# Dense pass of the expert sweep: moving the coefficient products and their high/low splits one tile further ahead of the matmuls

A Trainium2 kernel in raw Bass, reviewed for correctness before it was run.

## The reference

~~~python
import jax
import jax.numpy as jnp
from jax import lax
import numpy as np
D_MODEL = 1024
BATCH = 1
SEQ = 1024
DEPTH = 1
MIX_WIDTH = D_MODEL
GLA_WIDTH = MIX_WIDTH // 2
POOL_WIDTH = MIX_WIDTH - GLA_WIDTH
GLA_HEADS = 4
GLA_DV = GLA_WIDTH // GLA_HEADS
GLA_DK = GLA_DV // 2
GLA_KEY_WIDTH = GLA_HEADS * GLA_DK
GLA_GATE_RANK = 16
GLA_TAU = 16.0
GLA_CHUNK = 64
POOL_WINDOWS = (2, 4, 8, 16)
POOL_GROUPS = len(POOL_WINDOWS)
POOL_GROUP_WIDTH = POOL_WIDTH // POOL_GROUPS
PEER_HEADS = 8
PEER_NKEYS = 128
PEER_EXPERTS = PEER_NKEYS * PEER_NKEYS
PEER_QDIM = 256
PEER_HALF = PEER_QDIM // 2
PEER_TOPK = 16
PEER_TOKEN_BLOCK = 128
N_MOD = 6
EPS = 1e-6
IN_SIZES = (GLA_KEY_WIDTH, GLA_KEY_WIDTH, GLA_WIDTH, GLA_WIDTH, GLA_GATE_RANK, GLA_GATE_RANK, POOL_WIDTH)
IN_COLS = sum(IN_SIZES)
IN_SPLITS = tuple(int(s) for s in np.cumsum(IN_SIZES)[:-1])
kernel_name = "hybrid_gla_pool_peer_encoder_layer"
def rmsnorm(x, g):
    xf = x.astype(jnp.float32)
    y = xf * lax.rsqrt(jnp.mean(xf * xf, axis=-1, keepdims=True) + EPS)
    return (y * g.astype(jnp.float32)).astype(x.dtype)
def gla_chunked(q, k, v, log_a, strict):
    B, H, S, dk = q.shape
    dv = v.shape[-1]
    C = GLA_CHUNK
    n = S // C
    qc = q.reshape(B, H, n, C, dk).astype(jnp.float32)
    kc = k.reshape(B, H, n, C, dk).astype(jnp.float32)
    vc = v.reshape(B, H, n, C, dv).astype(jnp.float32)
    b = jnp.cumsum(log_a.reshape(B, H, n, C, dk), axis=3)
    b_last = b[:, :, :, -1:, :]
    q_dec = qc * jnp.exp(b)
    k_inv = kc * jnp.exp(-b)
    k_end = kc * jnp.exp(b_last - b)
    scores = jnp.einsum('bhnid,bhnjd->bhnij', q_dec, k_inv)
    mask = jnp.tril(jnp.ones((C, C), dtype=bool), k=-1 if strict else 0)
    scores = jnp.where(mask, scores, 0.0)
    o_intra = jnp.einsum('bhnij,bhnjv->bhniv', scores, vc)
    u = jnp.einsum('bhnjd,bhnjv->bhndv', k_end, vc)
    gamma = jnp.exp(b_last[:, :, :, 0, :])
    def step(state, inp):
        g_n, u_n = inp
        return g_n[..., None] * state + u_n, state
    init = jnp.zeros((B, H, dk, dv), jnp.float32)
    _, s_prev = lax.scan(step, init, (jnp.moveaxis(gamma, 2, 0), jnp.moveaxis(u, 2, 0)))
    s_prev = jnp.moveaxis(s_prev, 0, 2)
    o_inter = jnp.einsum('bhnid,bhndv->bhniv', q_dec, s_prev)
    return (o_intra + o_inter).reshape(B, H, S, dv)
def gla_group(q, k, v, r, af, ab, w_af, b_af, w_ab, b_ab, g_head):
    B, S, _ = q.shape
    def heads(t, d):
        return t.reshape(B, S, GLA_HEADS, d).transpose(0, 2, 1, 3)
    qh = heads(q, GLA_DK) * (GLA_DK ** -0.5)
    kh = heads(k, GLA_DK)
    vh = heads(v, GLA_DV)
    log_af = jax.nn.log_sigmoid((af @ w_af + b_af).astype(jnp.float32)) / GLA_TAU
    log_ab = jax.nn.log_sigmoid((ab @ w_ab + b_ab).astype(jnp.float32)) / GLA_TAU
    o_f = gla_chunked(qh, kh, vh, heads(log_af, GLA_DK), strict=False)
    o_b = jnp.flip(gla_chunked(jnp.flip(qh, 2), jnp.flip(kh, 2), jnp.flip(vh, 2),
                               jnp.flip(heads(log_ab, GLA_DK), 2), strict=True), 2)
    o = jnp.transpose(o_f + o_b, (0, 2, 1, 3)).astype(q.dtype)
    o = rmsnorm(o, g_head.reshape(GLA_HEADS, GLA_DV)).reshape(B, S, GLA_WIDTH)
    return o * jax.nn.silu(r)
def pool_group(p, w_pool, pool_scale):
    B, S, W = p.shape
    pf = p.astype(jnp.float32)
    cs = jnp.concatenate([jnp.zeros((B, 1, W), jnp.float32), jnp.cumsum(pf, axis=1)], axis=1)
    pos = jnp.arange(S)
    outs = []
    for gi, w in enumerate(POOL_WINDOWS):
        sl = slice(gi * POOL_GROUP_WIDTH, (gi + 1) * POOL_GROUP_WIDTH)
        lo = jnp.clip(pos - w // 2, 0, S)
        hi = jnp.clip(pos + w // 2, 0, S)
        seg = cs[:, :, sl]
        total = seg[:, hi] - seg[:, lo]
        count = (hi - lo).astype(jnp.float32)[None, :, None]
        outs.append(total / count - pf[:, :, sl])
    pooled = jnp.stack(outs, axis=2).astype(p.dtype)
    y = jnp.einsum('bsgc,gcd->bsgd', pooled, w_pool)
    return y.reshape(B, S, POOL_WIDTH) * pool_scale
def peer_ffn(h, w_q, sub_keys, u_tab, v_tab):
    B, S, D = h.shape
    T = B * S
    K = PEER_TOPK
    ht = h.reshape(T, D)
    q = (ht @ w_q).reshape(T, PEER_HEADS, 2, PEER_HALF)
    s = jnp.einsum('thpd,hpnd->thpn', q, sub_keys).astype(jnp.float32)
    vals, idx = lax.top_k(s, K)
    cand = vals[:, :, 0, :, None] + vals[:, :, 1, None, :]
    top_s, top_pos = lax.top_k(cand.reshape(T, PEER_HEADS, K * K), K)
    i1 = jnp.take_along_axis(idx[:, :, 0], top_pos // K, axis=-1)
    i2 = jnp.take_along_axis(idx[:, :, 1], top_pos % K, axis=-1)
    experts = (i1 * PEER_NKEYS + i2).reshape(T, PEER_HEADS * K)
    gates = jax.nn.softmax(top_s, axis=-1).reshape(T, PEER_HEADS * K)
    nb = T // PEER_TOKEN_BLOCK
    def block(args):
        xb, eb, gb = args
        a = jax.nn.gelu(jnp.einsum('td,ted->te', xb, u_tab[eb]), approximate=False)
        coeff = (gb * a.astype(jnp.float32)).astype(xb.dtype)
        return jnp.einsum('te,ted->td', coeff, v_tab[eb])
    y = lax.map(block, (ht.reshape(nb, PEER_TOKEN_BLOCK, D),
                        experts.reshape(nb, PEER_TOKEN_BLOCK, PEER_HEADS * K),
                        gates.reshape(nb, PEER_TOKEN_BLOCK, PEER_HEADS * K)))
    return y.reshape(B, S, D)
def setup_inputs(seed: int = 0) -> dict:
    key = jax.random.key(seed)
    ks = jax.random.split(key, 24)
    L, D = DEPTH, D_MODEL
    f32 = jnp.float32
    def nrm(k, shape, scale):
        return jax.random.normal(k, shape, f32) * scale
    def gain(k, shape):
        return 1.0 + 0.01 * jax.random.normal(k, shape, f32)
    return {
        "x": jax.random.normal(ks[0], (BATCH, SEQ, D), f32),
        "c": jax.random.normal(ks[1], (BATCH, D), f32),
        "w_mod": nrm(ks[2], (L, D, N_MOD * D), 0.5 * D ** -0.5),
        "b_mod": nrm(ks[3], (L, N_MOD * D), 0.01),
        "g_pre_mix": gain(ks[4], (L, D)),
        "g_post_mix": gain(ks[5], (L, D)),
        "w_in": nrm(ks[6], (L, D, IN_COLS), D ** -0.5),
        "w_alpha_f": nrm(ks[7], (L, GLA_GATE_RANK, GLA_KEY_WIDTH), GLA_GATE_RANK ** -0.5),
        "b_alpha_f": nrm(ks[8], (L, GLA_KEY_WIDTH), 0.01),
        "w_alpha_b": nrm(ks[9], (L, GLA_GATE_RANK, GLA_KEY_WIDTH), GLA_GATE_RANK ** -0.5),
        "b_alpha_b": nrm(ks[10], (L, GLA_KEY_WIDTH), 0.01),
        "g_gla_head": gain(ks[11], (L, GLA_WIDTH)),
        "w_pool": nrm(ks[12], (L, POOL_GROUPS, POOL_GROUP_WIDTH, POOL_GROUP_WIDTH), POOL_GROUP_WIDTH ** -0.5),
        "pool_scale": gain(ks[13], (L, POOL_WIDTH)),
        "w_out": nrm(ks[14], (L, MIX_WIDTH, D), MIX_WIDTH ** -0.5),
        "g_pre_ffn": gain(ks[15], (L, D)),
        "g_post_ffn": gain(ks[16], (L, D)),
        "w_peer_q": nrm(ks[17], (L, D, PEER_HEADS * PEER_QDIM), D ** -0.5),
        "peer_sub_keys": nrm(ks[18], (L, PEER_HEADS, 2, PEER_NKEYS, PEER_HALF), PEER_HALF ** -0.5),
        "peer_u": nrm(ks[19], (L, PEER_EXPERTS, D), D ** -0.5),
        "peer_v": nrm(ks[20], (L, PEER_EXPERTS, D), PEER_HEADS ** -0.5),
    }
def reference(x, c, w_mod, b_mod, g_pre_mix, g_post_mix, w_in, w_alpha_f, b_alpha_f, w_alpha_b, b_alpha_b,
              g_gla_head, w_pool, pool_scale, w_out, g_pre_ffn, g_post_ffn, w_peer_q, peer_sub_keys,
              peer_u, peer_v):
    cond = jax.nn.silu(c)
    for l in range(DEPTH):
        mod = cond @ w_mod[l] + b_mod[l]
        sh1, sc1, gt1, sh2, sc2, gt2 = [m[:, None, :] for m in jnp.split(mod, N_MOD, axis=-1)]
        h = rmsnorm(x, g_pre_mix[l]) * (1 + sc1) + sh1
        z = h @ w_in[l]
        q, k, v, r, af, ab, p = jnp.split(z, IN_SPLITS, axis=-1)
        o_gla = gla_group(q, k, v, r, af, ab, w_alpha_f[l], b_alpha_f[l], w_alpha_b[l], b_alpha_b[l],
                          g_gla_head[l])
        o_pool = pool_group(p, w_pool[l], pool_scale[l])
        mix = jnp.concatenate([o_gla.astype(x.dtype), o_pool.astype(x.dtype)], axis=-1) @ w_out[l]
        x = x + gt1 * rmsnorm(mix, g_post_mix[l])
        h2 = rmsnorm(x, g_pre_ffn[l]) * (1 + sc2) + sh2
        y = peer_ffn(h2, w_peer_q[l], peer_sub_keys[l], peer_u[l], peer_v[l])
        x = x + gt2 * rmsnorm(y, g_post_ffn[l])
    return x
_drawn_inputs = setup_inputs
def setup_inputs(seed=0):
    import zlib
    import numpy as np
    out = dict(_drawn_inputs(seed))
    spreads = {}
    factors = {'g_pre_mix': 2.835,
     'g_post_mix': 3.119,
     'b_alpha_f': 7.443,
     'b_alpha_b': 6.528,
     'g_gla_head': 4.303,
     'pool_scale': 3.539,
     'g_post_ffn': 8.0}
    for name, (base, spread) in spreads.items():
        noise = np.random.default_rng([zlib.crc32(name.encode()), seed]).standard_normal(out[name].shape)
        drawn = base * np.exp(spread * noise) if base else spread * noise
        out[name] = jnp.asarray(drawn.astype(out[name].dtype))
    for name, factor in factors.items():
        out[name] = (out[name] * factor).astype(out[name].dtype)
    return out
~~~

## The kernel before

This version passed the check below.

Parts that the change does not touch are left out, as marked.

~~~python
from contextlib import ExitStack
import numpy as np
import concourse.bass as bass
from concourse import mybir
F32 = mybir.dt.float32
F32R = mybir.dt.float32r
U32 = mybir.dt.uint32
ALU = mybir.AluOpType
ACT = mybir.ActivationFunctionType
AX = mybir.AxisListType.X
P = 128
D = 1024
S = 1024
KC = D // P
TT = S // P
HALF = 512
N_MOD = 6
EPS = 1e-6
GLA_HEADS, GLA_DK, GLA_DV = 4, 64, 128
PAIRS = GLA_HEADS // 2
CHUNK = 64
NCHUNK = S // CHUNK
TAU = 16.0
RANK = 16
WINDOWS = (2, 4, 8, 16)
PAD = WINDOWS[-1] // 2
HEADS, NKEYS, TOPK = 8, 128, 16
QTILES = 2 * HEADS
LOWEST = -3.0e38
N = NKEYS
CHOSEN = HEADS * TOPK
CAND = TOPK + (TOPK - 1) * TOPK // 2
EARLY = 3
GATHERED = 4
LATE = TT - EARLY
DENSE = TT - GATHERED
DTOK = DENSE * P
HEAD_TILES = EARLY
STAGES = 4
RAWS, SPLITS, GELUS, ACTS, ROWS = 4, 3, 3, 4, 7
TURN = 8
ROUND = 6
TOPK_STAGES = 13
PAIRS_OF_HEADS = HEADS // 2
TOPK_ORDER = (1, 2, 3, 4, 0)
TOPK_TILES = TT - HEAD_TILES
HEADS_STAGES = ((0, 1), (2, 3), (4, 5, 6), (7, 8, 9), (10, 11), (12,))
HEADS_LAST = len(HEADS_STAGES)
STEP_STAGES = ((0, 1), (2,), (3,), (4, 5), (6, 7), (8, 9), (10,), (11,), (12,))
PAIR_STEPS = len(STEP_STAGES)
SOFTMAX_AT = PAIRS_OF_HEADS * PAIR_STEPS
TOPK_FROM, TOPK_PERIOD = 7, 40
BATCH = 8
GTOK = 2 * BATCH
GROUP = 8
GATE_BATCHES = P // BATCH
GATE_STEPS = GATE_BATCHES + 1
GATES_FROM, GATES_EVERY = 46, 3
GATES_BEFORE = lambda m: len([s for s in range(DENSE * GATE_STEPS) if s % GATE_STEPS and GATES_FROM + GATES_EVERY * s < m])
EARLY_BATCHES, EARLY_BLOCKS = GATES_BEFORE(N + 2), (GATES_BEFORE(N) + 1) // 2
DENSE_FROM = GATES_FROM + GATES_EVERY * (DENSE * GATE_STEPS - 1) + 3
DENSE_ORDER = (2, 3, 0, 1)
GATE_PIECES = 2
POOL_ADDS = 2
ROWS_FROM, PICKS, BEATS = 133, 4, 4
ROW_EVERY = (5 / 12, 7 / 12)
PICKS_FROM, PICKS_AHEAD = N + 0.75, 12
LEAD = (1.5, 2.5)
VECS = [("b_mod", N_MOD * KC), ("g_pre_mix", KC), ("g_post_mix", KC), ("b_alpha_f", PAIRS),
        ("b_alpha_b", PAIRS), ("g_gla_head", GLA_HEADS), ("pool_scale", 4), ("g_pre_ffn", KC), ("g_post_ffn", KC)]
VCOL = {}
for _name, _n in VECS:
    VCOL[_name] = (sum(n for _, n in VCOL.values()), _n)
NVEC = sum(n for _, n in VECS)
MOD_TILES = N_MOD * KC
MOD_FIRST = 2 * KC
MOD_AT, MOD_GROUP = (3, 4, 5, 7, 8, 10, 11), 5
QKRP = 12
EXP_AT, SCAN_AT, SCANS_BY = (3, 6), (6, 9), 9
QUERY_TILES = (1, 2)
XN_GROUPS = ((0, 1, 2), (3, 4, 5), (6, 7))
# ... lines 82 to 96 left out
def layer(nc, t_in, out):
    g = Layer(nc, t_in, out)
    with ExitStack() as ctx:
        def sem(name):
            return ctx.enter_context(nc.semaphore(name))
        def small(name, shape, dt=F32):
            return ctx.enter_context(nc.sbuf_tensor(name, shape, dt))
        g.sem = sem
        g.x1_d = nc.dram_tensor("x1_d", (TT, P, D), F32, kind="Internal").ap()
        g.s_d = nc.dram_tensor("s_d", (TOPK_TILES, HEADS // 2, P, 2, 2, NKEYS), F32, kind="Internal").ap()
        g.act_early = nc.dram_tensor("act_early", (NKEYS, P, EARLY * P), F32, kind="Internal").ap()
        g.act_late = nc.dram_tensor("act_late", (NKEYS, P, LATE * P), F32, kind="Internal").ap()
        g.gate_d = nc.dram_tensor("gate_d", (DTOK // GTOK, P, NKEYS, GTOK), F32, kind="Internal").ap()
        g.gate_rows_d = nc.dram_tensor("gate_rows_d", (1, 2 * D), F32, kind="Internal").ap()
# ... lines 111 to 133 left out
        with nc.psum_tensor("mix0", [P, D], F32) as mix0, nc.psum_tensor("mix1", [P, D], F32) as mix1:
# ... lines 135 to 139 left out
def modulation(g):
# ... lines 141 to 151 left out
    def sem(name):
        g.early_sems.append(g.early.enter_context(nc.semaphore(name)))
# ... lines 154 to 168 left out
    g.acc = [g.banks.enter_context(nc.psum_tensor(f"acc{n}", [P, S], F32)) for n in range(2)]
    tp = [g.banks.enter_context(nc.psum_tensor(f"turn{n}", [P, S], F32)) for n in range(2)]
# ... lines 171 to 191 left out
    def scalar(act):
        act.wait_ge(c_in, 16)
        act.activation(g.silu_row[:], g.silu_row[:], ACT.Silu).then_inc(silu_ready, 1)
        squares = 0
        for n, tiles in enumerate(XN_GROUPS):
            for t in tiles[1:]:
                act.wait_ge(x_in[t], 16)
                if squares:
# ... lines 200 to 204 left out
            act.wait_ge(eps_ready, 1)
            cols = slice(tiles[0], tiles[-1] + 1)
            act.activation(g.rstd[:, cols], g.ssq[:, cols], ACT.Sqrt, scale=1.0 / D, bias=g.eps[:]).then_inc(root_ready, 1)
        act.wait_ge(g.w_raw_in[0], 16)
# ... lines 209 to 220 left out
    def vector(dve):
# ... lines 222 to 242 left out
        def normalize(n):
            tiles = XN_GROUPS[n]
            cols = slice(tiles[0], tiles[-1] + 1)
            dve.wait_ge(root_ready, n + 1)
            dve.reciprocal(g.rstd[:, cols], g.rstd[:, cols]).then_inc(rstd_ready, 1)
            dve.wait_ge(rstd_ready, n + 1)
            for t in tiles:
                last = dve.tensor_scalar(x[:, t, :], x[:, t, :], g.rstd[:, t:t + 1], None, ALU.mult)
            last.then_inc(xn_ready, 1)
# ... lines 252 to 275 left out
    def tensor(pe):
        starts = {tiles[0]: n for n, tiles in enumerate(XN_GROUPS)}
        def turn(k):
            if k >= 2:
                pe.wait_ge(hf_ready, k - 1)
                pe.wait_ge(a_hi_ready, k - 1)
            for t in range(TT):
                if k == 0 and t in starts:
                    pe.wait_ge(xn_ready, starts[t] + 1)
                last = pe.transpose(tp[k % 2][:, t * P:(t + 1) * P], x[:, t, k * P:(k + 1) * P], g.ident)
# ... lines 286 to 301 left out
def projections(g):
# ... lines 303 to 328 left out
    POOL_AT = {1: 0, 3: 1, 4: 2, 6: 3}
# ... lines 330 to 333 left out
    VP = KC * HALF // D
# ... lines 335 to 337 left out
    with g.banks, nc.Block() as block:
# ... lines 339 to 343 left out
        def _(sp):
# ... lines 345 to 353 left out
            for n in range(2, QKRP + 1 + VP):
                if n + 2 < QKRP + 1 + VP:
                    sp.wait_ge(lo_ready, n + 1)
                    sp.dma_start(raw[n % 2][:], weight_tile(i, n + 2)).then_inc(raw_in[n % 2], 16)
                if n in MOD_AT and n != MOD_AT[-1]:
                    sp.wait_ge(mod_done, MOD_AT.index(n) + 1)
                    load_columns(MOD_AT.index(n) + 1)
# ... lines 361 to 506 left out
        def _(pe):
# ... lines 508 to 518 left out
            def logit(d, pair):
                if d == 0 and pair == 0:
                    pe.wait_ge(w_alpha_in, 16)
                    pe.wait_ge(tile_out, 1)
# ... lines 523 to 550 left out
END_ORDER = (1, 0)
def attention(g):
# ... lines 553 to 581 left out
    with ExitStack() as banks:
        bank = lambda name: banks.enter_context(nc.psum_tensor(name, [P, 4, P], F32))
        sps = banks.enter_context(nc.psum_tensor("sps", [P, 2, 2, 4, P], F32))
# ... lines 585 to 599 left out
        def _(pe):
# ... lines 601 to 636 left out
            for m in range(TT * PAIRS):
# ... lines 638 to 640 left out
                pe.wait_ge(sc_out, m + 1)
                if pair == 0 and t >= 2:
                    pe.wait_ge(o_out, t - 1)
                if m == 0:
# ... lines 645 to 660 left out
        def _(dve):
# ... lines 662 to 698 left out
            for m in range(TT * PAIRS):
# ... lines 700 to 705 left out
                last.then_inc(sc_out, 1)
                if m > 2 and m % PAIRS == 1:
                    invert(m // PAIRS - 1)
            invert(TT - 1)
# ... lines 710 to 760 left out
MIX_ORDER = (4, 5, 6, 7, 0, 1, 2, 3)
WO_SLOTS, WO_AHEAD = 6, 4
def mix_out(g):
# ... lines 764 to 782 left out
    with ExitStack() as banks:
        otp = [banks.enter_context(nc.psum_tensor(f"otp{n}", [P, KC, P], F32)) for n in range(2)]
# ... lines 785 to 892 left out
        def _(pe):
# ... lines 894 to 919 left out
            for n, t in order:
                k = MIX_ORDER[n]
                if t == 0 and n + 1 in (2, 3):
                    turn_head(n + 1)
                if t == 0:
# ... lines 925 to 1036 left out
    dve.drain()
    dve.tensor_tensor(gates, tops, tops[:, :, 0:1].to_broadcast([P, n, TOPK]), ALU.subtract).then_inc(g.shifted, 1)
def norm_topk(g, dve, gates, n, turn):
    norm = g.norm[:, 0:n]
    dve.wait_ge(g.exps, turn + 1)
    dve.tensor_reduce(norm, gates, AX, ALU.add)
    dve.drain()
    dve.reciprocal(norm, norm)
    dve.drain()
    return dve.tensor_tensor(gates, gates, norm.unsqueeze(2).to_broadcast([P, n, TOPK]), ALU.mult)
def chosen_rows(g, dve, s, chosen):
    dve.scalar_tensor_tensor(g.eidx[:, s, :].rearrange("p (h k) -> p h k", k=TOPK), chosen[:, :, :, 1], float(NKEYS),
                             chosen[:, :, :, 0], ALU.mult, ALU.add)
    dve.drain()
    return dve.tensor_scalar(g.aidx[:, s, :], g.eidx[:, s, :], float((EARLY if s < EARLY else LATE) * P),
                             g.token_col[:, s:s + 1], ALU.mult, ALU.add)
def token_numbers(g, dve):
    dve.scalar_tensor_tensor(g.match[:].rearrange("p a b -> p (a b)")[:, 0:P], g.ident, 1.0, g.iota, ALU.mult, ALU.mult,
                             accum_out=g.token_col[:, 0:1])
    dve.drain()
    for s in range(1, GATHERED):
        dve.tensor_scalar(g.token_col[:, s:s + 1], g.token_col[:, 0:1], float(s % EARLY * P), None, ALU.add)
def topk_turn(m):
    x, at = divmod(m - TOPK_FROM, TOPK_PERIOD)
    return (x, at) if m >= TOPK_FROM and x < TOPK_TILES else (None, None)
def gate_turn(m):
    step, odd = divmod(m - GATES_FROM, GATES_EVERY)
    if m < GATES_FROM or odd or step >= DENSE * GATE_STEPS:
        return None, None
    x, at = divmod(step, GATE_STEPS)
    return x, at - 1
def gate_batch(m):
    x, batch = gate_turn(m)
    return None if x is None or batch < 0 else x * GATE_BATCHES + batch
def onehot_buffer(b):
    return 0 if b < EARLY_BATCHES else 1
def gate_buffer(b):
    block = b // 2
    return block % 2 if block < EARLY_BLOCKS else 2
def gate_stores(s, block):
    return len([n for n in range(block) if gate_buffer(2 * n) == s])
def key_step(m):
    x, batch = gate_turn(m)
    if m < 2 or (x is not None and (batch < 0 or gate_batch(m) == 0)):
        return None
    return m < N, None if x is None else onehot_buffer(gate_batch(m))
def key_rounds(first):
    whole = lambda m: [key_step(n) for n in range(m, m + ROUND)]
    if first + ROUND > 2 * N or None in whole(first):
        return 0
    return next(n for n in range(1, 2 * N) if first + (n + 1) * ROUND > 2 * N or whole(first + n * ROUND) != whole(first))
def rows_by(m):
    if m < ROWS_FROM:
        return 0
    late = 2 * N - 1
    rows = 12 * (min(m, late) - ROWS_FROM + 1) // 5
    return min(GATHERED * CHOSEN, rows + max(0, m - late) * 12 // 7)
def row_issue(e):
    key_rows = rows_by(2 * N - 1)
    if e < key_rows:
        return ROWS_FROM + e * ROW_EVERY[0] - LEAD[0]
    return max(row_issue(key_rows - 1), 2 * N + (e - key_rows) * ROW_EVERY[1] - LEAD[1])
def picks_by(e):
    return min(GATHERED * CHOSEN, PICKS_AHEAD + e + 1) if e >= 0 else 0
def last_row_at(s):
    return next(m for m in range(3 * N) if rows_by(m) >= (s + 1) * CHOSEN)
def expert_buffers(g):
    nc, sem = g.nc, g.sem
    g.q = [g.at(f"q{s}", 4 * s, [P, S]) for s in range(2)]
    g.keys = g.at("keys", 8, [P, QTILES, NKEYS])
    g.stage = [g.at(f"stage{s}", 16 + 4 * s, [P, TT, NKEYS]) for s in range(STAGES)]
    g.tops_r = g.at("tops_r", 48, [P, HEAD_TILES, HEADS, TOPK])
    g.chosen_r = g.at("chosen_r", 49.5, [P, HEADS, HEAD_TILES, TOPK, 2])
    topk_buffers(g)
    free_hi, free_lo = g.at("free_hi", 128, [P, KC, S]), g.at("free_lo", 160, [P, KC, S])
    free_hi_r = g.at("free_hi_r", 128, [P, KC, S], F32R)
    g.onehot_1 = [g.at("onehot_1", 0, [P, BATCH, NKEYS], F32R)[:], free_hi_r[:, :, 0:NKEYS]]
    g.onehot_2 = [g.at("onehot_2", 4, [P, BATCH, 2 * NKEYS], F32R)[:], free_hi_r[:, :, NKEYS:3 * NKEYS]]
    blocks = [g.at(f"gate_block{s}", 12 + 8 * s, [P, KC, NKEYS // KC * GTOK])[:] for s in range(2)]
    g.gate_block = [*blocks, free_lo[:, :, 0:NKEYS // KC * GTOK]]
    g.ys = [g.at(f"ys{n}", 28 + 4 * n, [P, D]) for n in range(2)]
    g.x1_row = free_lo[:, :, NKEYS // KC * GTOK:EARLY * P]
    g.rows = [g.at(f"rows{s}", (0, 4, 8, 12, 16, 20, 24)[s], [P, D]) for s in range(ROWS)]
    g.total = g.at("total", 40, [P, D])
    g.picked_gates = g.at("picked_gates", 44, [P, GATHERED, CHOSEN])
    g.picked_act = g.at("picked_act", 46, [P, GATHERED * CHOSEN])
    g.raw = [g.at(f"raw{s}", 54 + 4 * s, [P, D]) for s in range(RAWS)]
    g.hi = [g.at(f"hi{s}", 70 + 4 * s, [P, D], F32R) for s in range(SPLITS)]
    g.lo = [g.at(f"lo{s}", 82 + 4 * s, [P, D], F32R) for s in range(SPLITS)]
    g.gelu = [g.at(f"gelu{s}", 94 + 2.5 * s, [P, LATE * P]) for s in range(GELUS)]
    g.slots = g.at("slots", 116, [P, 3, P])
    g.gate_hi = g.at("gate_hi", 117.5, [P, P], F32R)
    g.norm = g.at("norm", 194, [P, HEAD_TILES * HEADS])
    g.coef = g.at("coef", 194.25, [P, 2, TURN])
    g.gates_a = g.at("gates_a", 194.5, [P, 2, HEADS, TOPK])
    g.chosen_a = g.at("chosen_a", 120, [P, 2, HEADS, TOPK, 2])
    g.tops_a = g.at("tops_a", 122, [P, 2, HEADS, TOPK])
    g.s_work = [g.at(f"s_work{s}", 124 + 2 * s, [P, 2, 2, NKEYS]) for s in range(2)]
    g.eidx = g.at("eidx", 192, [P, GATHERED, CHOSEN], U32)
    g.aidx = g.at("aidx", 118, [P, GATHERED, CHOSEN], U32)
    g.act_in = [g.at(f"act_in{s}", 120 + 2 * s, [P, DTOK]) for s in range(ACTS)]
    g.cf = [g.at(f"cf{s}", (52, 48)[s], [P, DTOK]) for s in range(2)]
    g.c_hi = [g.at("c_hi0", 50, [P, DTOK], F32R)[:], *(free_hi_r[:, k, HALF:] for k in (0, 1))]
    g.c_lo = [g.at("c_lo0", 36, [P, DTOK], F32R)[:], *(free_hi_r[:, k, HALF:] for k in (2, 3))]
    g.junk = g.at("junk_y", 94, [P, D])
    g.gt = [g.at("gt0", 102, [P, KC, HALF])[:], free_lo[:, :, HALF:]]
    g.x1_dense = [g.at(f"x1_dense{t}", 102 + 4 * t, [P, D]) for t in range(DENSE)]
    g.y = g.rows[0:DENSE]
    g.keys_in = sem("keys_in")
    g.s_stored = [sem(f"s_stored{s}") for s in range(STAGES)]
    g.q_done, g.q_out, g.s_done, g.s_out = (sem(n) for n in ("q_done", "q_out", "s_done", "s_out"))
    g.heads_read, g.heads_done, g.pairs_read, g.pairs_done = (sem(n) for n in (
        "heads_read", "heads_done", "pairs_read", "pairs_done"))
    g.raw_in = [sem(f"raw_in{s}") for s in range(RAWS)]
    g.hi_ready, g.lo_ready, g.tile_done, g.gelu_done = (sem(n) for n in ("hi_ready", "lo_ready", "tile_done", "gelu_done"))
    g.act_stored = [sem(f"act_stored{s}") for s in range(GELUS)]
    g.s_in = [sem(f"s_in{s}") for s in range(2)]
    g.shifted, g.exps, g.slots_ready, g.slots_ps = (sem(n) for n in ("shifted", "exps", "slots_ready", "slots_ps"))
    g.compared, g.beats = sem("compared"), sem("beats")
    g.onehot_ready, g.gate_ps, g.gate_high, g.gate_out = (sem(n) for n in (
        "onehot_ready", "gate_ps", "gate_high", "gate_out"))
    g.gate_stored = [sem(f"gate_stored{s}") for s in range(3)]
    g.chosen_ready, g.coef_ready, g.rows_done = (sem(n) for n in ("chosen_ready", "coef_ready", "rows_done"))
    g.picked_in = [sem(f"picked_in{s}") for s in range(PICKS)]
    g.rows_in = [sem(f"rows_in{s}") for s in range(ROWS)]
    g.total_ready, g.total_ssq, g.total_root, g.total_scaled, g.total_out, g.total_stored, g.x1_row_in = (sem(n) for n in (
        "total_ready", "total_ssq", "total_root", "total_scaled", "total_out", "total_stored", "x1_row_in"))
    g.act_in_sem = [sem(f"act_in_sem{s}") for s in range(ACTS)]
    g.gt_in = [sem(f"gt_in{s}") for s in range(2)]
# ... lines 1166 to 1187 left out
def expert_product(g, pe, m, later=0):
# ... lines 1189 to 1200 left out
    for k in range(KC):
        wh, wl = w_hi[:, k * P:(k + 1) * P], w_lo[:, k * P:(k + 1) * P]
        for w, a, first, last in ((wh, g.a_hi, k == 0, False), (wh, g.a_lo, False, False), (wl, g.a_hi, False, k == KC - 1)):
            for dst, cols in parts:
                done = pe.matmul(dst, w, a[:, k, cols], start=first, stop=last)
        if m >= N and k % 2 and k < KC - 1:
            done.then_inc(g.beats, 1)
    done.then_inc(g.tile_done, 1)
# ... lines 1209 to 1284 left out
def sweeps_sync(g, sp):
# ... lines 1286 to 1304 left out
    for m in range(2 * N):
        sp.wait_ge(g.lo_ready, m + 1)
        load_raw(g, sp, m + RAWS)
        x, at = topk_turn(m)
        if x is not None and at % PAIR_STEPS == 1 and at // PAIR_STEPS < PAIRS_OF_HEADS:
            k = x * PAIRS_OF_HEADS + at // PAIR_STEPS + 1
            if k < TOPK_TILES * PAIRS_OF_HEADS:
                load_pair(k)
        x, batch = gate_turn(m - 1)
        if x is not None and batch > 0 and batch % 2 == 1:
            b = x * GATE_BATCHES + batch
            sp.wait_ge(g.gate_out, b + 1)
# ... lines 1317 to 1332 left out
    for n in range(N):
# ... lines 1334 to 1343 left out
        group, part = n // GROUP + 1, n % GROUP
        if group < N // GROUP and part < KC // GATE_PIECES:
            if n == 0:
                sp.wait_ge(g.tile_done, 2 * N)
            elif part == 0:
                sp.wait_ge(g.cf_ready, n)
            load_gates(g, sp, group, range(part * GATE_PIECES, (part + 1) * GATE_PIECES))
        if n == N - GROUP + 1:
            sp.wait_ge(g.cf_ready, N - GROUP)
            for t in range(DENSE):
                sp.dma_start(g.x1_dense[t][:], g.x1_d[GATHERED + t]).then_inc(g.x1_dense_in, 16)
        gathered_steps(m)
    for m in range(3 * N, last_row_at(GATHERED - 1) + 5):
        gathered_steps(m)
    for q, t in enumerate(DENSE_ORDER):
        if q < POOL_ADDS:
            sp.wait_ge(g.y_added, q + 1)
        else:
            sp.wait_ge(g.y_out, q + 1 - POOL_ADDS)
        n = GATHERED + t
        sp.dma_start(g.out[n * P:(n + 1) * P, :], g.y[t][:]).then_inc(g.y_stored, 16)
    sp.wait_ge(g.total_stored, 16 * GATHERED)
    sp.wait_ge(g.y_stored, 16 * DENSE)
def sweeps_scalar(g, act):
    def exponents(gates, turn):
        act.wait_ge(g.shifted, turn + 1)
        act.activation(gates, gates, ACT.Exp).then_inc(g.exps, 1)
    def gate_evacuation(b):
        act.wait_ge(g.gate_ps, b + 1)
        s = gate_buffer(b)
        if b % 2 == 0:
            act.wait_ge(g.gate_stored[s], 16 * gate_stores(s, b // 2))
        act.activation(g.gate_columns(b), g.gate_psum(0), ACT.Copy).then_inc(g.gate_high, 1)
    def weigh(b, part):
        act.wait_ge(g.compared, b + 1)
        onehot, first = g.onehot_2[onehot_buffer(b)], b % GATE_BATCHES * BATCH
        gate = (g.gate_hi[:].bitcast(F32), g.slots[:, 2, :])[part]
        for t in range(BATCH):
            last = act.activation(onehot[:, t, part * NKEYS:(part + 1) * NKEYS], onehot[:, t, NKEYS:].bitcast(F32), ACT.Copy,
                                  scale=gate[:, first + t:first + t + 1])
        last.then_inc(g.onehot_ready, 1)
    def activate(m):
        act.wait_ge(g.tile_done, m + 1)
        if m >= GELUS:
            act.wait_ge(g.act_stored[m % GELUS], 16 * (m // GELUS))
        if m < N:
            act.activation(g.gelu[m % GELUS][:, 0:EARLY * P], g.mps[m % 2][:, 0:EARLY * P], ACT.Gelu).then_inc(g.gelu_done, 1)
        else:
            wide = LATE * P // 2
            act.activation(g.gelu[m % GELUS][:].rearrange("p (a b) -> p a b", b=wide),
                           g.mps[m % 2][:].rearrange("p (a b) -> p a b", b=HALF)[:, :, 0:wide], ACT.Gelu).then_inc(g.gelu_done, 1)
    def split_coefficients(n):
        act.wait_ge(g.cf_ready, n + 1)
        if n == 0:
            act.wait_ge(g.heads_done, HEADS)
        if n >= SPLITS:
            act.wait_ge(g.tile_done, 2 * N + n - SPLITS + 1)
        split_hi(act, g.c_hi[n % SPLITS], g.cf[n % 2][:]).then_inc(g.chi_ready, 1)
    def gathered_root(s):
        act.wait_ge(g.total_ready, s + 1)
        if s:
            act.wait_ge(g.total_out, s)
        if s < GATHERED - 1:
            act.activation(g.x1_row, g.total[:].rearrange("p (k c) -> p k c", k=KC), ACT.Square, accum_out=g.ssq[:, s:s + 1])\
               .then_inc(g.total_ssq, 1)
        else:
            act.activation(g.junk[:], g.total[:], ACT.Square, accum_out=g.ssq[:, s:s + 1]).then_inc(g.total_ssq, 1)
        act.wait_ge(g.total_ssq, s + 1)
        act.activation(g.rstd[:, s:s + 1], g.ssq[:, s:s + 1], ACT.Sqrt, scale=1.0 / D, bias=g.eps[:]).then_inc(g.total_root, 1)
    for m in range(3 * N):
        if m >= 2 * N - 1 and m + 1 < 3 * N:
            split_coefficients(m + 1 - 2 * N)
        if m + 2 < 3 * N:
            split_expert_hi(g, act, m + 2)
        if gate_batch(m - 1) is not None:
            gate_evacuation(gate_batch(m - 1))
        if gate_batch(m + 1) is not None:
            weigh(gate_batch(m + 1), 0)
        if m == HEADS_LAST + 1:
            exponents(g.gates_r, 0)
        x, at = topk_turn(m)
        if x is not None and at == SOFTMAX_AT + 1:
            exponents(g.gates_a[:, x % 2], x + 1)
        for s in range(GATHERED):
            if m == last_row_at(s) + 1:
                gathered_root(s)
        if m < 2 * N:
            activate(m)
        if gate_batch(m + 1) is not None:
            weigh(gate_batch(m + 1), 1)
    for q, t in enumerate(DENSE_ORDER):
        n = GATHERED + t
        act.wait_ge(g.y_summed, q + 1)
        act.activation(g.junk[:], g.yps[t], ACT.Square, accum_out=g.ssq[:, n:n + 1]).then_inc(g.y_ssq, 1)
        act.wait_ge(g.y_ssq, q + 1)
        act.activation(g.rstd[:, n:n + 1], g.ssq[:, n:n + 1], ACT.Sqrt, scale=1.0 / D, bias=g.eps[:]).then_inc(g.y_root, 1)
def sweeps_vector(g, dve):
    def take_slots(x):
        dve.wait_ge(g.slots_ps, x + 1)
        dve.tensor_copy(g.slots[:], g.sps_all[:, 0, 0:3, :])
        dve.drain()
        dve.tensor_copy(g.gate_hi[:], g.slots[:, 2, :])
        dve.drain()
        dve.tensor_tensor(g.slots[:, 2, :], g.slots[:, 2, :], g.gate_hi[:].bitcast(F32), ALU.subtract)
        dve.drain()
    def compare(b):
        first = b % GATE_BATCHES * BATCH
        if b:
            dve.wait_ge(g.gate_ps, b)
        full = [P, BATCH, NKEYS]
        u = onehot_buffer(b)
        for n, rows in enumerate((g.onehot_1[u], g.onehot_2[u][:, :, NKEYS:])):
            last = dve.tensor_tensor(rows, g.iota.unsqueeze(1).to_broadcast(full),
                                     g.slots[:, n, first:first + BATCH].unsqueeze(2).to_broadcast(full), ALU.is_equal)
        last.then_inc(g.compared, 1)
    def add_gate_low(b):
        dve.wait_ge(g.gate_high, b + 1)
        dst = g.gate_columns(b)
        dve.tensor_tensor(dst, dst, g.gate_psum(1), ALU.add).then_inc(g.gate_out, 1)
    def topk_steps(m):
        x, at = topk_turn(m)
        if x is None:
            return
        pair, step = divmod(at, PAIR_STEPS)
        gates = g.gates_a[:, x % 2]
        if pair < PAIRS_OF_HEADS:
            k = x * PAIRS_OF_HEADS + pair
            if step == 0:
                dve.wait_ge(g.s_in[k % 2], 16 * (k // 2 + 1))
            for stage in STEP_STAGES[step]:
                pair_stage(g, dve, x, pair, stage)
        elif at == SOFTMAX_AT:
            shift_topk(g, dve, gates, g.tops_a[:, x % 2], HEADS)
        elif at == SOFTMAX_AT + 2:
            last = norm_topk(g, dve, gates, HEADS, x + 1)
            if x < DENSE:
                last.then_inc(g.slots_ready, 1)
            else:
                dve.drain()
                dve.tensor_copy(g.picked_gates[:, EARLY, :].rearrange("p (h k) -> p h k", k=TOPK), gates)
                chosen_rows(g, dve, EARLY, g.chosen_a[:, x % 2]).then_inc(g.chosen_ready, 1)
    def first_tiles(m):
        if m < HEADS_LAST:
            for stage in HEADS_STAGES[m]:
                head_stage(g, dve, HEADS - 1, stage)
        if m == HEADS_LAST:
            shift_topk(g, dve, g.gates_r, g.tops_r[:].rearrange("p c h k -> p (c h) k"), HEAD_TILES * HEADS)
        if m == HEADS_LAST + 2:
            norm_topk(g, dve, g.gates_r, HEAD_TILES * HEADS, 0)
            for c in range(HEAD_TILES):
                last = chosen_rows(g, dve, c, g.chosen_r[:, :, c])
            last.then_inc(g.chosen_ready, 1)
    def add_row(e):
        turn, col = divmod(e, TURN)
        cols = slice(turn * TURN, (turn + 1) * TURN)
        if col == 0:
            dve.wait_ge(g.picked_in[turn % PICKS], 16 * TURN * (turn // PICKS + 1))
            gates = g.picked_gates[:].rearrange("p a b -> p (a b)")
            dve.tensor_tensor(g.coef[:, turn % 2, :], g.picked_act[:, cols], gates[:, cols], ALU.mult).then_inc(g.coef_ready, 1)
            dve.wait_ge(g.coef_ready, turn + 1)
        row, coef = g.rows[e % ROWS], g.coef[:, turn % 2, col:col + 1]
        sums, row = g.ys[e % 2][:], row[:]
        dve.wait_ge(g.rows_in[e % ROWS], 16 * (e // ROWS + 1))
        if e % CHOSEN < 2:
            dve.tensor_scalar(sums, row, coef, None, ALU.mult).then_inc(g.rows_done, 1)
        else:
            dve.wait_ge(g.rows_done, e - 1)
            dve.scalar_tensor_tensor(sums, row, coef, sums, ALU.mult, ALU.add).then_inc(g.rows_done, 1)
    def sum_gathered(s):
        dve.wait_ge(g.rows_done, (s + 1) * CHOSEN)
        if s:
            dve.wait_ge(g.total_stored, 16 * s)
        dve.tensor_tensor(g.total[:], g.ys[0][:], g.ys[1][:], ALU.add).then_inc(g.total_ready, 1)
    def finish_gathered(s):
        dve.wait_ge(g.total_root, s + 1)
        dve.reciprocal(g.rstd[:, s:s + 1], g.rstd[:, s:s + 1])
        dve.drain()
        dve.scalar_tensor_tensor(g.total[:], g.total[:], g.rstd[:, s:s + 1], g.gate_rows[:, 1, :], ALU.mult, ALU.mult)\
           .then_inc(g.total_scaled, 1)
        dve.wait_ge(g.total_scaled, s + 1)
        dve.wait_ge(g.x1_row_in, 16 * (s + 1))
        total = g.total[:].rearrange("p (k c) -> p k c", k=KC)
        dve.tensor_tensor(total, total, g.x1_row, ALU.add).then_inc(g.total_out, 1)
    def coefficients(n):
        if n >= 2:
            dve.wait_ge(g.clo_ready, n - 1)
        dve.wait_ge(g.act_in_sem[n % ACTS], 16 * (n // ACTS + 1))
        if n % GROUP == 0:
            dve.wait_ge(g.gt_in[n // GROUP % 2], 16 * KC * (n // GROUP // 2 + 1))
        pieces = lambda a: a[:].rearrange("p (k j t) -> p k j t", k=KC, t=GTOK)
        gates = g.gt[n // GROUP % 2].rearrange("p k (j n t) -> p k j n t", n=GROUP, t=GTOK)[:, :, :, n % GROUP, :]
        dve.tensor_tensor(pieces(g.cf[n % 2]), gates, pieces(g.act_in[n % ACTS]), ALU.mult)\
           .then_inc(g.cf_ready, 1)
    def coefficients_lo(n):
        dve.wait_ge(g.chi_ready, n + 1)
        split_lo(dve, g.c_lo[n % SPLITS], g.cf[n % 2][:], g.c_hi[n % SPLITS]).then_inc(g.clo_ready, 1)
    for m in range(3 * N):
        if 2 * N - 2 <= m < 3 * N - 2:
            coefficients(m + 2 - 2 * N)
        if m + 2 < 3 * N:
            split_expert_lo(g, dve, m + 2)
        if 2 * N - 1 <= m < 3 * N - 1:
            coefficients_lo(m + 1 - 2 * N)
        first_tiles(m)
        x, batch = gate_turn(m - 1)
        if x is not None and batch < 0:
            take_slots(x)
        elif x is not None:
            add_gate_low(x * GATE_BATCHES + batch)
        if gate_batch(m + 2) is not None:
            compare(gate_batch(m + 2))
        topk_steps(m)
        for s in range(GATHERED):
            if m == last_row_at(s) + 3:
                finish_gathered(s)
        for e in range(rows_by(m - 1), rows_by(m)):
            add_row(e)
            if e % CHOSEN == CHOSEN - 1:
                sum_gathered(e // CHOSEN)
    if last_row_at(GATHERED - 1) + 3 >= 3 * N:
        finish_gathered(GATHERED - 1)
    for q, t in enumerate(DENSE_ORDER):
        n = GATHERED + t
        dve.wait_ge(g.y_root, q + 1)
        dve.reciprocal(g.rstd[:, n:n + 1], g.rstd[:, n:n + 1])
        dve.drain()
        dve.scalar_tensor_tensor(g.y[t][:], g.yps[t], g.rstd[:, n:n + 1], g.gate_rows[:, 1, :], ALU.mult, ALU.mult)\
           .then_inc(g.y_scaled, 1)
        if q < POOL_ADDS:
            continue
        dve.wait_ge(g.y_scaled, q + 1)
        dve.wait_ge(g.x1_dense_in, 16 * DENSE)
        dve.tensor_tensor(g.y[t][:], g.y[t][:], g.x1_dense[t][:], ALU.add).then_inc(g.y_out, 1)
def sweeps_gpsimd(g, pool):
    v_table = g.i["v"].rearrange("n p d -> (n p) d")
    act_tables = [a.rearrange("n p s -> (n p s)").unsqueeze(1) for a in (g.act_early, g.act_late)]
    index = lambda a, e: a[:, e // CHOSEN, e % CHOSEN:e % CHOSEN + 1]
    def act_complete(last):
        for s in range(GELUS):
            pool.wait_ge(g.act_stored[s], 16 * ((last - s) // GELUS + 1))
    def pick_act(e):
        turn = e // TURN
        if e == EARLY * CHOSEN:
            act_complete(2 * N - 1)
            pool.wait_ge(g.chosen_ready, 2)
        if turn >= PICKS and e % TURN == 0:
            pool.wait_ge(g.picked_in[turn % PICKS], 16 * TURN * (turn // PICKS))
        pool.indirect_dma_start(out=g.picked_act[:, e:e + 1], out_offset=None, in_=act_tables[e // (EARLY * CHOSEN)],
                                in_offset=bass.IndirectOffsetOnAxis(ap=index(g.aidx, e), axis=0))\
            .then_inc(g.picked_in[turn % PICKS], 16)
    def fetch_row(e):
        if e >= ROWS:
            pool.wait_ge(g.rows_done, e - ROWS + 1)
        pool.indirect_dma_start(out=g.rows[e % ROWS][:], out_offset=None, in_=v_table,
                                in_offset=bass.IndirectOffsetOnAxis(ap=index(g.eidx, e), axis=0))\
            .then_inc(g.rows_in[e % ROWS], 16)
    def pace(position):
        if position >= 2 * N - LEAD[1]:
            return
        tile, beat = divmod(int(BEATS * min(position, 3 * N - 1)), BEATS)
        if beat:
            pool.wait_ge(g.beats, (BEATS - 1) * (tile - N) + beat)
        else:
            pool.wait_ge(g.tile_done, tile)
    pool.wait_ge(g.chosen_ready, 1)
    act_complete(N - 1)
    for e in range(GATHERED * CHOSEN):
# ... lines 1611 to 1623 left out
def sweeps_tensor(g, pe):
# ... lines 1625 to 1642 left out
    def dense_product(n, later=0):
# ... lines 1644 to 1648 left out
        for q, t in enumerate(DENSE_ORDER):
            if n == 0 and q == 0:
                pe.wait_ge(g.gate_out, DENSE * GATE_BATCHES)
            if n == 0 and q >= 2:
                pe.wait_ge(g.gelu_done, 2 * N + q - 3)
            ch, cl = g.c_hi[s][:, t * P:(t + 1) * P], g.c_lo[s][:, t * P:(t + 1) * P]
            for k, (c, v) in enumerate(((ch, v_hi), (ch, v_lo), (cl, v_hi))):
                for half in range(2):
                    cols = slice(half * HALF, (half + 1) * HALF)
                    done = pe.matmul(g.yps[t][:, cols], c, v[:, cols], start=n == 0 and k == 0, stop=n == N - 1 and k == 2)
            if n == N - 1:
                done.then_inc(g.y_summed, 1)
# ... lines 1661 to 1664 left out
    def key_steps(m):
        expert_product(g, pe, m)
        x, batch = gate_turn(m)
        if x is not None and batch < 0:
            transpose_slots(x)
        elif x is not None:
# ... lines 1671 to 1689 left out
def experts(g):
    nc = g.nc
    expert_buffers(g)
    with nc.psum_tensor("sps_all", [P, 2, TT, NKEYS], F32) as sps_all, nc.Block() as block:
# ... lines 1694 to 1720 left out
def lay_out(a):
    f = np.ascontiguousarray
    one = {k: np.asarray(v)[0] for k, v in a.items() if k not in ("x", "c")}
    cols = lambda v: np.asarray(v).reshape(-1, P).T
    tiles = lambda w, n: f(w.reshape(KC, P, n, P).transpose(2, 1, 0, 3).reshape(n, P, KC * P))
    rows = lambda w: f(w.reshape(-1, P, w.shape[1]).transpose(1, 0, 2))
    w_in = one["w_in"]
# ... lines 1728 to 1740 left out
    return {
# ... lines 1742 to 1747 left out
        "w_mod": f(one["w_mod"].T.reshape(MOD_TILES, P, D)),
        "w_qkrp": tiles(np.concatenate([q, k, r, p], 1), QKRP),
        "w_rank": tiles(rank, 1)[0],
        "w_v": f(v.reshape(4, 2, P, vw).transpose(0, 2, 1, 3).reshape(4, P, 2 * vw)),
        "w_alpha": w_alpha,
        "w_pool": f(one["w_pool"].transpose(1, 0, 2)),
        "w_out": rows(one["w_out"]),
        "w_q": tiles(one["w_peer_q"], QTILES),
        "keys": f(one["peer_sub_keys"].reshape(QTILES, NKEYS, P).transpose(2, 0, 1)),
        "u": f(one["peer_u"].reshape(NKEYS, NKEYS, KC, P).transpose(1, 3, 2, 0).reshape(NKEYS, P, KC * P)),
        "v": f(one["peer_v"].reshape(NKEYS, NKEYS, D).transpose(1, 0, 2)),
    }
def kernel(**inputs):
# ... lines 1761 to 1764 left out
    t_in = {n[3:]: nc.dram_tensor(n, a.shape, F32, kind="ExternalInput").ap() for n, a in arrays.items()}
    out = nc.dram_tensor("out", (S, D), F32, kind="ExternalOutput").ap()
# ... lines 1767 to 1770 left out
~~~

## The change

In the dense value pass, each expert tile needs its gate-times-activation product in `cf`, then a high part from the Scalar engine and a low part from the Vector engine, before the matmuls can use it. The change runs this chain one tile further ahead, so the Tensor engine finds its coefficients ready sooner. Two small schedules, `coefficients_at` and `splits_at`, replace the inline conditions. At the start of the pass one trip takes two tiles to gain the lead, and every later trip takes one.

~~~diff
--- before.py
+++ after.py
@@ -1097,8 +1097,16 @@
         return ROWS_FROM + e * ROW_EVERY[0] - LEAD[0]
     return max(row_issue(key_rows - 1), 2 * N + (e - key_rows) * ROW_EVERY[1] - LEAD[1])
 def picks_by(e):
     return min(GATHERED * CHOSEN, PICKS_AHEAD + e + 1) if e >= 0 else 0
+def coefficients_at(m):
+    n = m - 2 * N
+    return [n + 2] if n < 0 else [2, 3] if n == 0 else [n + 3]
+def splits_at(m):
+    n = m - 2 * N
+    return [n + 1] if n < 1 else [2, 3] if n == 1 else [n + 2]
+def in_pass(tiles):
+    return [n for n in tiles if 0 <= n < N]
 def last_row_at(s):
     return next(m for m in range(3 * N) if rows_by(m) >= (s + 1) * CHOSEN)
 def expert_buffers(g):
     nc, sem = g.nc, g.sem
@@ -1410,10 +1418,10 @@
             act.activation(g.junk[:], g.total[:], ACT.Square, accum_out=g.ssq[:, s:s + 1]).then_inc(g.total_ssq, 1)
         act.wait_ge(g.total_ssq, s + 1)
         act.activation(g.rstd[:, s:s + 1], g.ssq[:, s:s + 1], ACT.Sqrt, scale=1.0 / D, bias=g.eps[:]).then_inc(g.total_root, 1)
     for m in range(3 * N):
-        if m >= 2 * N - 1 and m + 1 < 3 * N:
-            split_coefficients(m + 1 - 2 * N)
+        for n in in_pass(splits_at(m)):
+            split_coefficients(n)
         if m + 2 < 3 * N:
             split_expert_hi(g, act, m + 2)
         if gate_batch(m - 1) is not None:
             gate_evacuation(gate_batch(m - 1))
@@ -1537,14 +1545,16 @@
     def coefficients_lo(n):
         dve.wait_ge(g.chi_ready, n + 1)
         split_lo(dve, g.c_lo[n % SPLITS], g.cf[n % 2][:], g.c_hi[n % SPLITS]).then_inc(g.clo_ready, 1)
     for m in range(3 * N):
-        if 2 * N - 2 <= m < 3 * N - 2:
-            coefficients(m + 2 - 2 * N)
+        for n in in_pass(coefficients_at(m))[0:1]:
+            coefficients(n)
         if m + 2 < 3 * N:
             split_expert_lo(g, dve, m + 2)
-        if 2 * N - 1 <= m < 3 * N - 1:
-            coefficients_lo(m + 1 - 2 * N)
+        for n in in_pass(splits_at(m)):
+            coefficients_lo(n)
+        for n in in_pass(coefficients_at(m))[1:]:
+            coefficients(n)
         first_tiles(m)
         x, batch = gate_turn(m - 1)
         if x is not None and batch < 0:
             take_slots(x)
~~~

## The check

The check is the build for the chip, then a run in the instruction-level simulator with its race detector on. The run must end, and the outputs must be finite and agree with the reference within bounds. The ways it can end:

A. it passes
B. a data race: two accesses to the same memory (SBUF, PSUM or DRAM) that nothing orders, a PSUM bank conflict among them
C. a semaphore race: a wait that different increments can meet, or an increment or clear that is not ordered with a wait and can change what the wait sees
D. deadlock or hang: instructions wait on each other for ever, whether the build finds the cycle, the simulator stops, or the run times out
E. NaN or inf turns up in an output or on the way
F. wrong values: finite, but they differ from the reference by more than the check allows
G. a read of memory that was never written or still holds another tile's data, or an access out of bounds
H. the build refuses the kernel: no space, an operand or instruction that the hardware rules do not allow, or a check of the builder such as low-precision accumulation
I. the chip stops the program with an error

## The review, before the run

The change alters only when `coefficients(n)`, `split_coefficients(n)` and `coefficients_lo(n)` are issued. Their bodies, waits and buffers are untouched. The question is whether the new order still suits the old waits.

**Coverage.** `coefficients_at` yields 0 at m=2N-2, 1 at 2N-1, 2 and 3 at 2N, 4 at 2N+1, 5 at 2N+2, and so on. `splits_at` yields 0 at 2N-1, 1 at 2N, 2 and 3 at 2N+1, 4 at 2N+2. `in_pass` cuts both ends, so each tile 0..N-1 occurs once and in order. Increment totals on `cf_ready`, `chi_ready` and `clo_ready` are unchanged.

**`cf`, two slots (least trusted).** Vector writes `cf[n % 2]`, and Scalar and Vector read it. Reuse is guarded in `coefficients` by `if n >= 2: dve.wait_ge(g.clo_ready, n - 1)`, meaning the low split of tile n-2 is finished. In the lines shown, only `coefficients_lo` increments `clo_ready`, and it runs on the same in-order Vector stream. The low split of n-2 must therefore precede `coefficients(n)` in Vector program order.

The new Vector order is:
- m=2N-2: coefficients(0).
- m=2N-1: coefficients(1), then lo(0). `clo_ready` reaches 1.
- m=2N: coefficients(2) needs 1, which holds. Then lo(1) brings 2. Then coefficients(3), from the `[1:]` loop, needs 2, which holds.
- m=2N+1: `coefficients_at` returns `[4]`, and `in_pass(coefficients_at(m))[0:1]` issues it first in the trip. It waits for `clo_ready` ≥ 3. Only lo(0) and lo(1) have been issued, so the value is 2. The increment to 3 comes from lo(2), which is placed later in this same trip, after `split_expert_lo`.

Vector thus waits for an increment that stands behind the wait in its own queue. The `[0:1]` / `[1:]` split protects tile 3 by placing it after lo(1). Tile 4 needs the same treatment against lo(2) and does not get it.

From m=2N+2 on the order would be sound: coefficients(5) needs lo(3), issued at 2N+1, and coefficients(6) needs lo(4), issued at 2N+2. The old order was sound throughout, with coefficients(n) in trip 2N-2+n and lo(n-2) one trip earlier.

**What the other engines do.** Scalar at m=2N+1 can complete split_coefficients(2). For tile 3 it needs `cf_ready` ≥ 4, which is met, and `tile_done` ≥ 2N+1, which the first dense product supplies. Its later split of tile 4 needs `cf_ready` ≥ 5, which never comes. The dense matmuls can use tiles 0 and 1 but lack the low part of tile 2. No other engine supplies the missing increment, so every queue ends up waiting.

**`c_hi` and `c_lo`, three slots.** Tile 3 reuses slot 0. `split_coefficients` waits `g.tile_done, 2 * N + n - SPLITS + 1` = 2N+1, so dense tile 0 has finished reading. The low split follows through `chi_ready`. Safe.

**`act_in`, four slots.** coefficients(3) uses slot 3, and coefficients(4) reuses slot 0 behind `act_in_sem[0]` ≥ 32. The refill code is not shown. The data wait guards the read, so a problem there would be one of progress.

**`gt`.** Tiles 0 to 7 all lie in group 0, so the earlier issue crosses no group boundary during the start.

**Races before the stall.** coefficients(3) overwrites `cf[1]` after `clo_ready` ≥ 2. lo(1) itself waited for `chi_ready` ≥ 2, so Scalar's read of that slot is ordered too. No new unordered pair appears up to the stall.

**Shapes, dtypes and numerics.** These are unchanged; the same instructions are issued on the same slices.

Chances: A 3%, B 2%, C 1%, D 92%, E 0.5%, F 0.5%, G 0.5%, H 0.4%, I 0.1%.

Forecast: D.

## The result

The version deadlocked.

~~~text
DeadlockException: Deadlock detected!
simulate(): machine quiescent with 40 timeline(s) still parked — deadlock:
  core 0 I-12877: parked on SemWait { wait: SyncWait { sync_type: semaphore, id: 109, ant_name: Some("clo_r"), wait_mode: sem_ge_imm, wait_value: Some(3), wait_reg: None }, receive_overhead_ns: 11 }
  core 0 I-17333: parked on SemWait { wait: SyncWait { sync_type: semaphore, id: 250, ant_name: Some("rows_done"), wait_mode: sem_ge_imm, wait_value: Some(297), wait_reg: None }, receive_overhead_ns: 8 }
  core 0 I-22539: parked on DeviceAcquire { device: Engine { engine: PE, component: WAIT_STAGE }, role: OTHER, parts: DeviceParts { mask: 65535, mode: 0 } }
  core 0 I-22539: parked on SemWait { wait: SyncWait { sync_type: semaphore, id: 109, ant_name: Some("clo_r"), wait_mode: sem_ge_reg, wait_value: None, wait_reg: Some("PE_tmp_22536") }, receive_overhead_ns: 29 }
  core 0 I-22540: parked on DeviceAcquire { device: Engine { engine: PE, component: WAIT_STAGE }, role: OTHER, parts: DeviceParts { mask: 65535, mode: 0 } }
  core 0 I-22541: parked on DeviceAcquire { device: Engine { engine: PE, component: WAIT_STAGE }, role: OTHER, parts: DeviceParts { mask: 65535, mode: 0 } }
  core 0 I-22542: parked on DeviceAcquire { device: Engine { engine: PE, component: WAIT_STAGE }, role: OTHER, parts: DeviceParts { mask: 65535, mode: 0 } }
  core 0 I-22543: parked on DeviceAcquire { device: Engine { engine: PE, component: WAIT_STAGE }, role: OTHER, parts: DeviceParts { mask: 65535, mode: 0 } }
  core 0 I-22544: parked on DeviceAcquire { device: Engine { engine: PE, component: WAIT_STAGE }, role: OTHER, parts: DeviceParts { mask: 65535, mode: 0 } }
  core 0 I-22545: parked on DeviceAcquire { device: Engine { engine: PE, component: WAIT_STAGE }, role: OTHER, parts: DeviceParts { mask: 65535, mode: 0 } }
  core 0 I-22546: parked on DeviceAcquire { device: Engine { engine: PE, component: WAIT_STAGE }, role: OTHER, parts: DeviceParts { mask: 65535, mode: 0 } }
  core 0 I-22553: parked on DeviceAcquire { device: Engine { engine: PE, c
~~~

## The repair

A later version passed the same check. Against the failing version:

~~~diff
--- before.py
+++ after.py
@@ -1094,24 +1094,24 @@
 def row_issue(e):
     key_rows = rows_by(2 * N - 1)
     if e < key_rows:
         return ROWS_FROM + e * ROW_EVERY[0] - LEAD[0]
     return max(row_issue(key_rows - 1), 2 * N + (e - key_rows) * ROW_EVERY[1] - LEAD[1])
 def picks_by(e):
     return min(GATHERED * CHOSEN, PICKS_AHEAD + e + 1) if e >= 0 else 0
 def coefficients_at(m):
     n = m - 2 * N
-    return [n + 2] if n < 0 else [2, 3] if n == 0 else [n + 3]
+    first, last = ((n + 2,), ()) if n < 0 else ((2,), (3,)) if n == 0 else ((), (4,)) if n == 1 else ((n + 3,), ())
+    return [[q for q in part if 0 <= q < N] for part in (first, last)]
 def splits_at(m):
     n = m - 2 * N
-    return [n + 1] if n < 1 else [2, 3] if n == 1 else [n + 2]
-def in_pass(tiles):
-    return [n for n in tiles if 0 <= n < N]
+    tiles = (n + 1,) if n < 1 else (2, 3) if n == 1 else (n + 2,)
+    return [q for q in tiles if 0 <= q < N]
 def last_row_at(s):
     return next(m for m in range(3 * N) if rows_by(m) >= (s + 1) * CHOSEN)
 def expert_buffers(g):
     nc, sem = g.nc, g.sem
     g.q = [g.at(f"q{s}", 4 * s, [P, S]) for s in range(2)]
     g.keys = g.at("keys", 8, [P, QTILES, NKEYS])
     g.stage = [g.at(f"stage{s}", 16 + 4 * s, [P, TT, NKEYS]) for s in range(STAGES)]
     g.tops_r = g.at("tops_r", 48, [P, HEAD_TILES, HEADS, TOPK])
     g.chosen_r = g.at("chosen_r", 49.5, [P, HEADS, HEAD_TILES, TOPK, 2])
@@ -1413,19 +1413,19 @@
             act.wait_ge(g.total_out, s)
         if s < GATHERED - 1:
             act.activation(g.x1_row, g.total[:].rearrange("p (k c) -> p k c", k=KC), ACT.Square, accum_out=g.ssq[:, s:s + 1])\
                .then_inc(g.total_ssq, 1)
         else:
             act.activation(g.junk[:], g.total[:], ACT.Square, accum_out=g.ssq[:, s:s + 1]).then_inc(g.total_ssq, 1)
         act.wait_ge(g.total_ssq, s + 1)
         act.activation(g.rstd[:, s:s + 1], g.ssq[:, s:s + 1], ACT.Sqrt, scale=1.0 / D, bias=g.eps[:]).then_inc(g.total_root, 1)
     for m in range(3 * N):
-        for n in in_pass(splits_at(m)):
+        for n in splits_at(m):
             split_coefficients(n)
         if m + 2 < 3 * N:
             split_expert_hi(g, act, m + 2)
         if gate_batch(m - 1) is not None:
             gate_evacuation(gate_batch(m - 1))
         if gate_batch(m + 1) is not None:
             weigh(gate_batch(m + 1), 0)
         if m == HEADS_LAST + 1:
             exponents(g.gates_r, 0)
@@ -1540,25 +1540,25 @@
             dve.wait_ge(g.gt_in[n // GROUP % 2], 16 * KC * (n // GROUP // 2 + 1))
         pieces = lambda a: a[:].rearrange("p (k j t) -> p k j t", k=KC, t=GTOK)
         gates = g.gt[n // GROUP % 2].rearrange("p k (j n t) -> p k j n t", n=GROUP, t=GTOK)[:, :, :, n % GROUP, :]
         dve.tensor_tensor(pieces(g.cf[n % 2]), gates, pieces(g.act_in[n % ACTS]), ALU.mult)\
            .then_inc(g.cf_ready, 1)
     def coefficients_lo(n):
         dve.wait_ge(g.chi_ready, n + 1)
         split_lo(dve, g.c_lo[n % SPLITS], g.cf[n % 2][:], g.c_hi[n % SPLITS]).then_inc(g.clo_ready, 1)
     for m in range(3 * N):
-        for n in in_pass(coefficients_at(m))[0:1]:
+        for n in coefficients_at(m)[0]:
             coefficients(n)
         if m + 2 < 3 * N:
             split_expert_lo(g, dve, m + 2)
-        for n in in_pass(splits_at(m)):
+        for n in splits_at(m):
             coefficients_lo(n)
-        for n in in_pass(coefficients_at(m))[1:]:
+        for n in coefficients_at(m)[1]:
             coefficients(n)
         first_tiles(m)
         x, batch = gate_turn(m - 1)
         if x is not None and batch < 0:
             take_slots(x)
         elif x is not None:
             add_gate_low(x * GATE_BATCHES + batch)
         if gate_batch(m + 2) is not None:
             compare(gate_batch(m + 2))
~~~

## Which parts matter

Each of these was run through the same check:

- only the part of the repair at lines 1422 to 1422 (from `for n in in_pass(splits_at(m)):`) of the failing version: was refused by the build ("ValueError: I-5604: sem-ge-imm wait on semaphore #111 (cf_r) compares with -254, which the hardware reads as unsigned 4294967042. A wait value must be between 0 and 2147483647. /   line 1778, in kernel: r = run_bass_kernel_spmd(nc, [arrays], core_ids=[0])")
- only the part of the repair at lines 1553 to 1555 (from `for n in in_pass(splits_at(m)):`) of the failing version: was refused by the build ("IndexError: list index out of range /   line 137, in layer: experts(g) /   line 1720, in experts: @block.vector")

## Why

**The fault.** `coefficients(n)` begins with `if n >= 2: dve.wait_ge(g.clo_ready, n - 1)`. It reuses slot `g.cf[n % 2]`, so the low split of tile n-2 must be finished. In the lines shown, only `coefficients_lo` increments `clo_ready`, and it runs on the same in-order Vector stream.

Take N = 128 and count the Vector trips of the failing version:
- m=254: coefficients(0).
- m=255: coefficients(1), then lo(0). `clo_ready` is 1.
- m=256: coefficients(2) needs 1. lo(1) makes it 2. coefficients(3), from the `[1:]` loop, needs 2.
- m=257: `coefficients_at` returns `[n + 3]` = `[4]`. A one-element list falls wholly into `in_pass(coefficients_at(m))[0:1]`, so coefficients(4) comes first and needs 3. The holder, lo(2), comes later in the same trip, after `split_expert_lo`.

In code order the waiter stands ahead of the only instruction shown that can release it. `clo_ready` stays at 2.

**The tool's message.** I-12877 is parked on `clo_r` with `wait_value: Some(3)`, which is the wait of coefficients(4).

The `rows_done` wait of 297 fixes the trip independently. `rows_by(256)` is 12·123//5 + 12//7 = 295 + 1 = 296, and `rows_by(257)` is 295 + 24//7 = 298. Vector therefore had added 296 rows by the end of m=256, and the 297th stands in m=257 behind the stuck wait. GpSimd's `fetch_row(303)` waits for 303 - 7 + 1 = 297. With Vector held at the `clo_r` wait, that is the wait the message fits.

The Tensor engine is parked on the same `clo_r`, through a register. The value is not printed and the waiting lines of `dense_product` are left out. That it lacks the low part of tile 2 is an inference. The remaining visible entries, one of them under the same id I-22539, are Tensor entries parked on `DeviceAcquire`, and the list is cut off.

**What removes it.** The new `coefficients_at` returns two explicit parts. For n == 1 it gives `((), (4,))`, and for n == 0 it keeps `((2,), (3,))`. Together with `for n in coefficients_at(m)[1]:` after the low splits, tile 4 is issued at m=257 after lo(2) and lo(3), which bring `clo_ready` to 4 where the wait needs 3. From m=258 the first part is used again: coefficients(5) needs lo(3), already issued. This is a cure. The cycle is gone and the `cf` guard is unchanged.

The list returned by `splits_at` is the same inside the pass. Moving the range filter out of `in_pass` into the helpers, and the matching Scalar line, is only tidying.

**What the part runs show.** Neither reached the simulator:
- Line 1422 alone removes the filter while the old `splits_at` still returns n = -255 at m=0. The wait on `cf_ready` becomes -254, as the build says.
- Lines 1553 to 1555 alone index `[1]` of the old one-element list, hence the IndexError.

They show that the loop edits depend on the new helpers. They do not show that any one line suffices.

A smaller repair, not run: keep `in_pass`, and in the failing version issue tile 4 in the loop after the low splits when m equals 2N+1.

## On a chip

Yes, it would hang: Vector's queue is in order and no other instruction shown supplies the third increment, so the wait could never be met. The Trainium skill, "Debugging Trainium Hangs", lists an unsatisfiable set of semaphore waits among the usual causes of a kernel hang. No chip run is shown.

## The review in hindsight

The review was right. The deciding step was the listing of Vector's order trip by trip with the value of `clo_ready` beside each wait. It ended in "Only lo(0) and lo(1) have been issued, so the value is 2" against a wait for 3. The simulator parked on exactly that wait for 3.

It also saw why the code misleads: the `[0:1]` / `[1:]` split protects tile 3, which is second in its list, but not tile 4, which is alone in its own.

It did not work out where GpSimd would stop, though `rows_by` and the wait in `fetch_row` would have predicted a `rows_done` wait of 297 for a stall at the start of m=257. Its statement that the dense matmuls lack the low part of tile 2 fits the parked Tensor wait on `clo_r`, but the printed message gives no value to confirm it.

## What to carry to other kernels

When a software pipeline is moved further ahead, write out each engine's program order for the first trips, with the semaphore's value beside every wait. A wait whose only increments come from the same in-order engine needs the increment earlier in that engine's code. Check the trip after the one that takes two items: here the first catch-up trip was ordered correctly, and the next one, whose list had a single item, was not. A steady state that balances does not prove the trips leading to it.
